# A change to a kernel

A Trainium2 kernel in Tile. Each change is traced through the code before it is run; then its result is given, and at the end why.

## The inputs

From the reference program:

~~~python
D_MODEL = 1024
BATCH = 1
SEQ = 512
DEPTH = 1
EPS = 1e-6
D_FF = 2816
FFN_RES_WEIGHT = 0.5
CONV_DIM = D_MODEL
CONV_K = 3
GLA_HEADS = 4
GLA_DK = D_MODEL // 2 // GLA_HEADS
GLA_DV = D_MODEL // GLA_HEADS
GLA_QK = GLA_HEADS * GLA_DK
GLA_V = GLA_HEADS * GLA_DV
GATE_RANK = 16
GATE_TAU = 16.0
CHUNK = 64
IN_SIZES = (CONV_DIM, CONV_DIM, CONV_DIM, GLA_QK, GLA_QK, GLA_V, GATE_RANK, GLA_V, D_MODEL, D_MODEL)
IN_COLS = sum(IN_SIZES)
SPLIT_POINTS = tuple(int(s) for s in np.cumsum(IN_SIZES)[:-1])
GRID_W = 64
NA_HEADS = 8
NA_HEAD_DIM = 64
NA_WIDTH = NA_HEADS * NA_HEAD_DIM
NA_ROWS = 8
NA_COLS = 16
RET_HEADS = 4
RET_QK_DIM = 64
RET_V_DIM = 2 * RET_QK_DIM
RET_QK_WIDTH = RET_HEADS * RET_QK_DIM
RET_V_WIDTH = RET_HEADS * RET_V_DIM
RET_CHUNK = 128
ROPE_BASE = 10000.0
MIX_WIDTH = NA_WIDTH + RET_V_WIDTH
IN_WIDTH = 3 * NA_WIDTH + 2 * RET_QK_WIDTH + 2 * RET_V_WIDTH
D_FF_2 = 4 * D_MODEL
NEG = -1e30
F32 = jnp.float32
_drawn_inputs = setup_inputs
def setup_inputs(seed=0):
    out = dict(first_inputs(seed))
    for name, value in second_inputs(seed + 1).items():
        if name != "x":
            out[name + "_2"] = value
    return out
def setup_inputs(seed=0):
    import zlib
    import numpy as np
    out = dict(_drawn_inputs(seed))
    spreads = {}
    factors = {'norm_ffn1_g': 3.689,
     'gate_b': 3.791,
     'gla_norm_g': 8.0,
     'norm_ffn2_g': 6.05,
     'na_rpb_2': 127.178,
     'ret_norm_gain_2': 18.836,
     'norm_mix_2': 3.119,
     'norm_mlp_2': 9.711,
     'norm_final_2': 19.085}
    for name, (base, spread) in spreads.items():
        noise = np.random.default_rng([zlib.crc32(name.encode()), seed]).standard_normal(out[name].shape)
        drawn = base * np.exp(spread * noise) if base else spread * noise
        out[name] = __import__('jax').numpy.asarray(drawn.astype(out[name].dtype))
    for name, factor in factors.items():
        out[name] = (out[name] * factor).astype(out[name].dtype)
    return out
~~~

## The kernel

This version passes the check below. Parts that the changes do not touch are left out, as marked.

~~~python
from collections import deque
from contextlib import ExitStack
import numpy as np
import concourse.bass as bass
import concourse.tile as tile
from concourse import mybir
from concourse._compat import with_exitstack
F32 = mybir.dt.float32
F32R = mybir.dt.float32r
I32 = mybir.dt.int32
AF = mybir.ActivationFunctionType
ALU = mybir.AluOpType
AX = mybir.AxisListType
P = 128
S = 512
D = 1024
KD = 8
DFF = 2816
KF = 22
DFF2 = 4096
# ... lines 21 to 31 stand in the diff
        self.tok, self.pre, self.box = tok, pre, box
        step = 2 if tok else 4
        self.chunks = [(k, min(step, kt - k)) for k in range(0, kt, step)]
def timeline(events):
    events = sorted(events, key=lambda e: e[0])
    now = 0
    for at, f in events:
        while now < at:
            now += 1
            yield
        f()
class Core:
    def __init__(self, ctx, tc):
        self.tc = tc
        nc = self.nc = tc.nc
        self.const = ctx.enter_context(tc.tile_pool(name="const", bufs=1))
        self.big = ctx.enter_context(tc.tile_pool(name="big", bufs=1))
        self.stat = ctx.enter_context(tc.tile_pool(name="stat", bufs=10))
        self.small = ctx.enter_context(tc.tile_pool(name="small", bufs=4))
        self.wp = ctx.enter_context(tc.tile_pool(name="wp", bufs=3))
        self.bias = ctx.enter_context(tc.tile_pool(name="bias", bufs=4))
        self.wr = ctx.enter_context(tc.tile_pool(name="wr", bufs=4))
        self.ps = ctx.enter_context(tc.tile_pool(name="ps", bufs=4, space=bass.MemoryType.PSUM))
# ... lines 55 to 61 left out
    def t(self, dt=F32, shape=(P, S)):
        s = self.free_slots.popleft()
        self.low = min(self.low, len(self.free_slots))
        a = self.big.tile(list(shape), dt, tag=f"s{s}", name=f"s{s}")
        self.slot_of[id(a)] = (s, a)
        return a
    def drop(self, *tiles):
        for a in tiles:
            s, _ = self.slot_of.pop(id(a))
            self.free_slots.append(s)
    def sm(self, n, tag, dt=F32):
        return self.small.tile([P, n], dt, tag=tag, name=tag)
    def acc(self):
        return self.ps.tile([P, S], F32, tag="acc", name="acc")
    def ma(self):
        return self.pm.tile([P, S], F32, tag="ma", name="ma")
# ... lines 78 to 84 left out
    def spawn(self, gen):
        self.side.append(gen)
# ... lines 87 to 90 left out
    def load(self, c):
# ... lines 92 to 98 left out
    def split_w(self, c, raw):
        g, k0, nk = c
        n = nk * (512 if g.tok else P * len(g.ops))
        hi = self.wp.tile([P, 1024], F32R, tag="hi", name="hi")
        lo = self.wp.tile([P, 1024], F32R, tag="lo", name="lo")
        self.nc.scalar.activation(hi[:, :n], raw[:, :n], AF.Copy)
        self.nc.vector.tensor_tensor(lo[:, :n], raw[:, :n], hi[:, :n].bitcast(F32), ALU.subtract)
        return hi, lo
    def run(self, load_x, split_x):
# ... lines 108 to 111 left out
        first = ((0,), (1,), (2, 3), (4, 5), (6, 7))
        for j, xs in enumerate(first):
            for m in xs:
                load_x(m)
            if j < 4:
                raws[j] = self.load(chunks[j])
        for j, xs in enumerate(first):
# ... lines 119 to 122 left out
            if j == 2:
                raws[4] = self.load(chunks[4])
        for i, (g, k0, nk) in enumerate(chunks):
            for j in range(i, i + 4):
                if j < len(chunks) and j not in raws:
                    raws[j] = self.load(chunks[j])
# ... lines 129 to 131 left out
            if k0 == 0:
# ... lines 133 to 135 left out
                g.acc = [self.acc() for _ in range(4 if g.tok else len(g.ops))]
            hi, lo = parts[i]
            for kk in range(nk):
                k = k0 + kk
                st, sp = k == 0, k == g.kt - 1
                if g.tok:
                    xh, xl = g.ops[0][k]
                    wh, wl = hi[:, kk * 512:kk * 512 + 512], lo[:, kk * 512:kk * 512 + 512]
                    for b in range(4):
                        a, l = xh[:, b * P:b * P + P], xl[:, b * P:b * P + P]
                        nc.tensor.matmul(g.acc[b], lhsT=a, rhs=wh, start=st, stop=False)
# ... lines 147 to 149 left out
                else:
                    for m, op in enumerate(g.ops):
# ... lines 152 to 155 left out
                        wh, wl = hi[:, o:o + P], lo[:, o:o + P]
                        nc.tensor.matmul(g.acc[m], lhsT=wh, rhs=xh, start=st, stop=False)
# ... lines 158 to 160 left out
            if k0 + nk == g.kt:
                self.done.append(g)
# ... lines 163 to 175 left out
    def col(self, name, m):
        c = GAIN[name] + m
        return self.cst[:, c:c + 1]
    def split(self, src, scale=None):
        nc = self.nc
        hi, lo = self.t(F32R), self.t(F32R)
        if scale is None:
            nc.scalar.activation(hi, src, AF.Copy)
            nc.vector.tensor_tensor(lo, src, hi.bitcast(F32), ALU.subtract)
        else:
            nc.scalar.activation(hi, src, AF.Copy, scale=scale)
            nc.vector.scalar_tensor_tensor(lo, src, scale, hi.bitcast(F32), ALU.mult, ALU.subtract)
        return hi, lo
    def square_sum(self, total, src, scale=1.0, eng=None):
        nc = self.nc
        if total is None:
            total = self.t()
            nc.scalar.activation(total, src, AF.Square, scale=scale)
            return total
        sq = self.t()
        nc.scalar.activation(sq, src, AF.Square, scale=scale)
        (eng or nc.gpsimd).tensor_tensor(total, total, sq, ALU.add)
        self.drop(sq)
        return total
    def rsqrt(self, y, m):
        v = self.nc.vector
        n = y.shape[1]
        i, a = self.sm(n, f"ni{n}", I32), self.sm(n, f"na{n}")
        v.tensor_scalar(i, m.bitcast(I32), 1, None, ALU.logical_shift_right)
        v.tensor_scalar(y.bitcast(I32), i, -1.0, MAGIC, ALU.mult, ALU.add)
        for _ in range(3):
            self.newton(y, m, a)
    def newton(self, y, m, a):
# ... lines 209 to 211 left out
        v.scalar_tensor_tensor(y, a, 1.5, y, ALU.add, ALU.mult)
# ... lines 213 to 216 left out
    def rows(self, y):
        ps = self.ma()
        for b in range(4):
            self.nc.tensor.transpose(ps[:, b * P:b * P + P], y[:, b:b + 1].to_broadcast([P, P]), self.ident)
        return ps
    def spread(self, y):
        r = self.t()
        self.nc.scalar.activation(r, self.rows(y), AF.Copy)
        return r
    def norm(self, box, totals, mode="plain"):
        for _ in range(4):
            yield
        ps = self.ma()
        for n, a in enumerate(totals):
            self.col_sums(ps, 4 * n, a)
        m = self.sm(4, "nm")
        y = self.sm(4, "ny")
        self.nc.vector.tensor_scalar(m, ps[:, 0:4], 1.0 / D, EPS, ALU.mult, ALU.add)
        if mode == "twice":
            m2 = self.sm(8, "nm2")
            self.nc.vector.tensor_scalar(m2[:, 0:4], ps[:, 4:8], 1.0 / D, None, ALU.mult)
        self.drop(*totals)
        self.rsqrt(y, m)
        box["y"] = y
        if mode == "twice":
            z = self.sm(4, "nz")
            v = self.nc.vector
            v.tensor_tensor(m2[:, 4:8], m2[:, 0:4], y, ALU.mult)
            v.tensor_tensor(m2[:, 4:8], m2[:, 4:8], y, ALU.mult)
            m3 = self.sm(4, "nm")
            v.tensor_scalar(m3, m2[:, 4:8], 1.0, EPS, ALU.mult, ALU.add)
            self.rsqrt(z, m3)
            s = self.sm(4, "ns")
            v.tensor_tensor(s, z, y, ALU.mult)
            box["s"] = s
        for _ in range(6 if mode == "twice" else 3):
            yield
        if mode == "twice":
            box["S"] = self.spread(s)
# ... lines 256 to 263 stand in the diff
    v_.tensor_tensor(t, t, y, ALU.mult)
    v_.tensor_tensor(w2, t, t, ALU.mult)
    v_.tensor_scalar(u, w2, 1.0 / 19, 1.0 / 17, ALU.mult, ALU.add)
    for n in (15, 13, 11, 9, 7, 5, 3, 1):
        v_.tensor_tensor(u, u, w2, ALU.mult)
        v_.tensor_scalar(u, u, 1.0 / n, None, ALU.add)
    v_.tensor_tensor(u, u, t, ALU.mult)
# ... lines 271 to 277 stand in the diff
def plan_swiglu(c, w_gu, w_down, x, xs, box, gain, after):
    nc = c.nc
    h = {}
    def gate_up(j):
        def evac(ps):
            r = box["R"]
            s, u = c.t(), c.t()
            nc.vector.tensor_tensor(s, ps[0], r, ALU.mult)
            nc.scalar.activation(s, s, AF.Silu)
            nc.gpsimd.tensor_tensor(s, s, r, ALU.mult)
            nc.vector.tensor_tensor(u, ps[1], s, ALU.mult)
            h[j] = c.split(u)
            c.drop(s, u)
            if j == KF - 1:
                c.drop(r)
                for m in range(KD):
                    c.drop(*xs[m])
        return evac
    def down(g):
        def evac(ps):
            for i in range(2):
                m = 2 * g + i
                nc.vector.scalar_tensor_tensor(x[m], ps[i], 0.5, x[m], ALU.mult, ALU.add)
# ... lines 301 to 305 left out
    for j in range(KF):
        c.plan.append(Group(w_gu[j], KD, [xs, xs], gate_up(j), box=box))
    for g in range(4):
        c.plan.append(Group(w_down[g], KF, [h, h], down(g)))
class Final:
# ... lines 311 to 314 left out
    def __call__(self, m):
# ... lines 316 to 318 left out
        else:
            sq = c.t()
            nc.scalar.activation(sq, self.x[m], AF.Square)
            self.late.append(sq)
# ... lines 323 to 326 left out
    def close(self):
        c, nc, x = self.c, self.c.nc, self.x
        ps = c.ma()
# ... lines 330 to 335 left out
        m, y, a = c.sm(4, "nm"), c.sm(4, "ny"), c.sm(4, "na4")
        nc.vector.tensor_scalar(m, ps[:, 0:4], 1.0 / D, EPS, ALU.mult, ALU.add)
# ... lines 338 to 342 left out
        nc.scalar.activation(rs, r, AF.Copy)
# ... lines 344 to 352 left out
    def __init__(self, c, x, gain, mode="plain"):
        self.c, self.x, self.gain, self.mode = c, x, gain, mode
# ... lines 355 to 363 left out
    def sums(self, m, eng=None):
# ... lines 365 to 370 left out
def plan_mixer(c, w, w_v, w_glr, x, src, gwu, after):
    nc = c.nc
    xs, box = src.xs, src.box
    q, k, v, on, cs, os_, m1, ms, cf = {}, {}, {}, {}, {}, {}, {}, {}, {}
    gl = {}
    B64 = lambda a: a.rearrange("p (n c) -> p n c", c=64)
    wide = lambda a: a.unsqueeze(2).to_broadcast([P, 8, 64])
    def qk(g):
        def evac(ps):
            for i in range(2):
                dst, j, scale = (q, 2 * g + i, P ** -0.5) if g < 2 else (k, 2 * g - 4 + i, 1.0)
                dst[j] = c.t()
                nc.vector.scalar_tensor_tensor(dst[j], ps[i], scale, box["R"], ALU.mult, ALU.mult)
# ... lines 384 to 387 left out
    def values(g):
        def evac(ps):
            for b in range(4):
                v[b, g] = c.t()
                nc.scalar.activation(v[b, g], ps[b], AF.Copy, scale=box["y"][:, b:b + 1])
# ... lines 393 to 395 left out
    def gla():
        v_, a_, p_ = nc.vector, nc.scalar, nc.gpsimd
        one = c.ones[:, 0:1]
        units = [(h, pr) for h in range(4) for pr in range(4)]
        st, live, prep, o = {}, {}, {}, {}
        ysum = c.sm(16, "gm")
        def prep1(h):
            ps = c.ma()
            nc.tensor.matmul(ps, lhsT=gwu[:, h * P:h * P + P], rhs=gl["lr"][0:16, :], start=True, stop=True)
            z, e = c.t(), c.t()
            gb = c.cst[:, C_GB + h:C_GB + h + 1]
            a_.activation(e, ps, AF.Abs, bias=gb)
            v_.tensor_scalar(z, ps, gb, 0.0, ALU.add, ALU.min)
            a_.activation(e, e, AF.Exp, scale=-1.0)
            a_.activation(e, e, AF.Ln, bias=one)
            prep[h] = (z, e)
        def prep2(h):
            z, b = prep[h]
            v_.tensor_tensor(z, z, b, ALU.subtract)
            v_.tensor_tensor_scan(b, c.reset, z, 0.0, ALU.mult, ALU.add)
# ... lines 416 to 419 left out
            a_.activation(ep, z, AF.Exp, scale=1.0 / 16)
            a_.activation(em, z, AF.Exp, scale=-1.0 / 16)
            f = c.sm(28, "gf")
            v_.tensor_copy(f[:, 0:8], ref)
            v_.tensor_tensor(
                f[:, 8:16].rearrange("p (r n) -> p r n", n=2), last.unsqueeze(2).to_broadcast([P, 4, 2]),
# ... lines 426 to 430 left out
            a_.activation(f, f, AF.Exp, scale=1.0 / 16)
            prep[h] = (ep, em, z, b, f)
        def prep3(h):
            ep, em, ks, qi, f = prep[h]
            p_.tensor_tensor(ep, ep, q[h], ALU.mult)
# ... lines 436 to 441 left out
            four = lambda a: a.unsqueeze(2).to_broadcast([P, 4, 64])
# ... lines 443 to 445 left out
            prep[h] = (ep, em, ks, qi, cr, f)
            st[h, 0] = None
            o[h] = (c.t(), c.t())
        def part_a(h, pr):
            qr, kr, ks, qi, cr, f = prep[h]
            s, n = slice(pr * P, pr * P + P), 64 * pr
            ps = c.ma()
            nc.tensor.matmul(ps[:, 0:P], lhsT=kr[:, s], rhs=qr[:, s], start=True, stop=True)
            nc.tensor.matmul(ps[0:64, 64:P], lhsT=cr[:, n:n + 64], rhs=cr[:, 256 + n:320 + n], start=True, stop=True)
            nc.tensor.transpose(ps[:, P:2 * P], ks[:, s], c.ident)
            sc = c.sct[pr % 2]
            kt = c.t(shape=(P, P))
            a_.activation(kt, ps[:, P:2 * P], AF.Copy)
            v_.copy_predicated(sc, c.mask, ps[:, 0:P])
            live[h, pr] = (sc, kt)
        def part_b(h, pr):
            sc, kt = live[h, pr]
            if pr < 3:
                f = prep[h][5]
                vo = 256 * (h % 2)
                ps = c.ma()
                nc.tensor.matmul(ps[:, 0:256], lhsT=kt, rhs=v[pr, h // 2][:, vo:vo + 256], start=True, stop=True)
                new = st[h, pr + 1] = c.t(shape=(P, 256))
                if pr == 0:
                    v_.tensor_copy(new, ps[:, 0:256])
                else:
                    v_.scalar_tensor_tensor(new, st[h, pr], f[:, 24 + pr:25 + pr], ps[:, 0:256], ALU.mult, ALU.add)
            c.drop(kt)
        def part_c(h, pr):
            sc, kt = live.pop((h, pr))
            qi = prep[h][3]
            vv = v[pr, h // 2]
            ps = c.ma()
            s = st.pop((h, pr))
            for d in range(2):
                vo = 256 * (h % 2) + P * d
                out = ps[:, P * d:P * d + P]
                nc.tensor.matmul(out, lhsT=vv[:, vo:vo + P], rhs=sc, start=True, stop=s is None)
                if s is not None:
                    nc.tensor.matmul(
                        out, lhsT=s[:, P * d:P * d + P], rhs=qi[:, pr * P:pr * P + P], start=False, stop=True
                    )
            for d in range(2):
                a_.activation(o[h][d][:, pr * P:pr * P + P], ps[:, P * d:P * d + P], AF.Copy)
            if s is not None:
                c.drop(s)
            if pr == 3:
                c.drop(*prep[h][:5])
        def head_sum(h):
            tot = c.square_sum(None, o[h][0])
            live[h] = c.square_sum(tot, o[h][1])
        def head_mean(h):
            pt = c.ma()
            tot = live.pop(h)
            c.col_sums(pt, 0, tot)
            c.drop(tot)
            v_.tensor_scalar(ysum[:, 4 * h:4 * h + 4], pt[:, 0:4], 1.0 / 256, EPS, ALU.mult, ALU.add)
        def head_roots():
            live["y"] = c.sm(16, "gy")
            c.rsqrt(live["y"], ysum)
# ... lines 506 to 509 left out
        def head_scale(h):
            r = c.spread(live["y"][:, 4 * h:4 * h + 4])
# ... lines 512 to 517 left out
        ev = []
        step = 4
        for h in range(4):
            t0 = 17 + 4 * step * h
            ev += [(t0 - 16, lambda h=h: prep1(h)), (t0 - 12, lambda h=h: prep2(h)), (t0 - 8, lambda h=h: prep3(h))]
            for pr in range(4):
                t = t0 + step * pr
                ev += [
                    (t, lambda h=h, pr=pr: part_a(h, pr)),
                    (t + 3, lambda h=h, pr=pr: part_b(h, pr)),
                    (t + 8, lambda h=h, pr=pr: part_c(h, pr)),
                ]
            t = t0 + 4 * step + 6
            ev += [(t, lambda h=h: head_sum(h)), (t + 5, lambda h=h: head_mean(h))]
        t += 7
        ev += [(t, head_roots), (62, c.log_decay)]
        for h in range(4):
            ev.append((t + 4 + 2 * h, lambda h=h: head_scale(h)))
        return timeline(ev)
    def conv(m):
        def evac(ps):
# ... lines 539 to 544 left out
            nc.vector.scalar_tensor_tensor(y[:, 1:], a[:, :-1], c.col("cw1", m), y[:, 1:], ALU.mult, ALU.add)
            nc.vector.scalar_tensor_tensor(y[:, 2:], a[:, :-2], c.col("cw0", m), y[:, 2:], ALU.mult, ALU.add)
# ... lines 547 to 582 left out
    def merge_gla(j):
        def evac(ps):
# ... lines 585 to 588 left out
            nc.gpsimd.tensor_tensor(s, s, m1[j], ALU.add)
# ... lines 590 to 596 left out
    def proj(g):
        def evac(ps):
            for i in range(2):
                m = 2 * g + i
                nc.vector.tensor_tensor(x[m], ps[i], x[m], ALU.add)
# ... lines 602 to 607 left out
    for g in range(4):
        c.plan.append(Group(w[next(it)], KD, [xs, xs], qk(g), box=box))
    c.plan.append(Group(w_glr, KD, [xs], glr))
    for g in range(2):
        c.plan.append(Group(w_v[g], KD, [xs], values(g), tok=True))
    for g in range(4):
        c.plan.append(Group(w[next(it)], KD, [xs, xs], conv(2 * g)))
        c.plan.append(Group(w[next(it)], KD, [xs, xs], conv(2 * g + 1)))
        c.plan.append(Group(w[next(it)], KD, [xs, xs], conv_out(g)))
    for j in range(KD):
        c.plan.append(Group(w[next(it)], KD, [xs, cs], merge_conv(j)))
    for g in range(4):
        c.plan.append(Group(w[next(it)], KD, [xs, xs], gate_o(g)))
    for j in range(KD):
        c.plan.append(Group(w[next(it)], KD, [xs, os_], merge_gla(j)))
    for g in range(4):
        c.plan.append(Group(w[next(it)], KD, [ms, ms], proj(g)))
MIX_ORDER = (0, 4, 5, 6, 7, 1, 2, 3)
def plan_attention(c, w, w_rv, w_out, x, src, rpbw, dram, after):
    nc = c.nc
    xs, box = src.xs, src.box
    v_, a_, p_ = nc.vector, nc.scalar, nc.gpsimd
    nq, nk, nv, nvt, rr, rv, ms = {}, {}, {}, {}, {}, {}, {}
    st, dw, o, rg = {}, {}, {}, {}
    scaled = set()
    at = {m: i for i, m in enumerate(MIX_ORDER)}
    perm_n = lambda a: a.rearrange("p (r b c) -> p r b c", b=4, c=16)
    perm_p = lambda a: a.rearrange("p (b r c) -> p r b c", b=4, c=16)
    BAND = [0, 8, 24, 32]
    def new_x(m):
        v_.scalar_tensor_tensor(x[m], x[m], c.col("gf", m), box["R"], ALU.mult, ALU.mult)
# ... lines 639 to 670 stand in the diff
            sc = 1.0 if kind == "q" else 0.125
            v_.scalar_tensor_tensor(a, ps[0], sc, box["S"], ALU.mult, ALU.mult)
            v_.scalar_tensor_tensor(b, ps[1], sc, box["S"], ALU.mult, ALU.mult)
            t = c.t()
            cos, sin = st["cos"], st["sin"]
            def first():
                p_.tensor_tensor(t, a, cos, ALU.mult)
                p_.tensor_tensor(u, b, sin, ALU.mult)
            def second():
                v_.tensor_tensor(t, t, u, ALU.subtract)
                p_.tensor_tensor(a, a, sin, ALU.mult)
# ... lines 682 to 692 stand in the diff
            st[kind] = c.spawn(timeline([(0, first), (3, second), (6, third)]))
        return evac
    def ret_values(ps):
        for b in range(4):
            rv[b] = c.t()
            a_.activation(rv[b], ps[b], AF.Copy, scale=box["s"][:, b:b + 1])
        for n in ("dist", "q", "k"):
# ... lines 700 to 734 stand in the diff
        def spreads(h):
            ps = c.ma()
            c.col_sums(ps, 0, sq[h])
            c.drop(sq[h])
            v_.tensor_scalar(sums[:, 4 * h:4 * h + 4], ps[:, 0:4], 1.0 / P, EPS, ALU.mult, ALU.add)
        def roots():
            st["y"] = c.sm(16, "gy")
# ... lines 742 to 748 stand in the diff
            c.drop(r)
            scaled.add(h)
# ... lines 751 to 762 stand in the diff
        return timeline(ev)
    def close(h):
        if h in scaled and h in rg:
            def part():
                ms[at[4 + h]] = c.split(rg[h])
                c.drop(rg[h], o[h])
            p_.tensor_tensor(rg[h], rg[h], o[h], ALU.mult)
            c.spawn(timeline([(2, part)]))
    def ret_gate(g):
        def evac(ps):
            for i in range(2):
                h = 2 * g + i
                rg[h] = c.t()
                v_.tensor_tensor(rg[h], ps[i], box["S"], ALU.mult)
                a_.activation(rg[h], rg[h], AF.Silu)
            if g == 1:
                c.drop(box["S"])
                for m in range(KD):
# ... lines 781 to 784 left out
    def heads(kind):
        def evac(ps):
            for i, (dst, j) in enumerate(kind):
                n, r = perm_n(ps[i]), perm_n(box["S"])
                if dst is nq:
                    nq[j] = c.t()
                    v_.tensor_tensor(perm_p(nq[j]), n, r, ALU.mult)
                elif dst is nk:
                    nk[j] = c.t()
                    v_.tensor_tensor(nk[j], ps[i], box["S"], ALU.mult)
# ... lines 795 to 800 left out
                        v_.tensor_tensor(d, rows(ps[i], b), rows(box["S"], b), ALU.mult)
            if (len(nq), len(nvt)) == (1, 4):
                st["na"] = c.spawn(attend())
            if new_left:
                for _ in range(2):
                    new_x(new_left.pop(0))
        return evac
    new_left = list(range(KD))
    def attend():
        units = [(2 * j + i, p) for j in range(4) for p in range(2) for i in range(2)]
        nc.scalar.preload_act_table_set("natural_log_exp_and_others")
        live, bias, out = {}, {}, {}
# ... lines 813 to 819 left out
        def mask_bias(h):
            b = bias[h].rearrange("p (d r c) -> p d r c", d=3, c=32)
            m = c.nmask.rearrange("p (d c) -> p d c", c=32).unsqueeze(2).to_broadcast([P, 3, 8, 32])
            p_.tensor_tensor(b, b, m, ALU.add)
        def values(half, b):
            ps = c.ma()
            for i in range(2):
                for j in range(2):
                    o = 256 * (b % 2) + P * i
                    nc.tensor.transpose(
                        ps[:, 256 * i + P * j:256 * i + P * j + P], nvt[2 * half + j, b // 2][:, o:o + P], c.ident
                    )
            nv[b, half] = c.t()
            a_.activation(nv[b, half], ps, AF.Copy)
            if b % 2:
                c.drop(nvt[2 * half, b // 2], nvt[2 * half + 1, b // 2])
        def part_a(h, p):
            j, r = h // 2, slice(64 * (h % 2), 64 * (h % 2) + 64)
            ps = c.ma()
            keys = nk[j][r].rearrange("p (r c) -> p r c", c=64)
            for i in range(2):
                b = 2 * p + i
                nc.tensor.matmul(
                    ps[:, 256 * i:256 * i + 256], lhsT=nq[j][r, b * P:b * P + P], rhs=keys[:, :, BAND[b]:BAND[b] + 32],
                    start=True, stop=True,
                )
            e = c.t()
            mx, sm = (c.stat.tile([P, 2], F32, tag=n, name=n) for n in ("mx", "sm"))
            v_.scalar_tensor_tensor(e, ps, 0.125, bias[h][:, 256 * p:256 * p + 512], ALU.mult, ALU.add)
            v_.tensor_reduce(mx, e.rearrange("p (b k) -> p b k", b=2), AX.X, ALU.max, negate=True)
            for i in range(2):
                w = e[:, 256 * i:256 * i + 256]
                a_.activation(w, w, AF.Exp, bias=mx[:, i:i + 1], accum_out=sm[:, i:i + 1])
            live[h, p] = (e, sm)
            if p and h % 2:
                c.drop(nq[j], nk[j])
        def part_b(h, p):
            e, sm = live[h, p]
            v_.reciprocal(sm, sm)
            ps = c.ma()
            for i in range(4):
                nc.tensor.transpose(ps[:, i * P:i * P + P], e[:, i * P:i * P + P], c.ident)
            a_.activation(e, ps, AF.Copy)
        def part_c(h, p):
            e, sm = live.pop((h, p))
            j, d = h // 2, 64 * (h % 2)
            if (h % 2, p) == (0, 0):
                out[j] = c.t()
            ps = c.ma()
            for i in range(2):
                for k in range(2):
                    o = 256 * k + 64 * (h % 4)
                    nc.tensor.matmul(
                        ps[:, 64 * i:64 * i + 64], lhsT=e[:, 256 * i + P * k:256 * i + P * k + P],
                        rhs=nv[2 * p + i, h // 4][:, o:o + 64], start=k == 0, stop=k == 1,
                    )
            c.drop(e)
            v_.tensor_tensor(
                out[j][:, 256 * p:256 * p + 256].rearrange("p (b n) -> p b n", b=2)[:, :, d:d + 64],
                ps[:, 0:P].rearrange("p (b n) -> p b n", b=2), sm.unsqueeze(2).to_broadcast([P, 2, 64]), ALU.mult,
            )
        def part_d(j):
            ps = c.ma()
            for b in range(4):
                nc.tensor.transpose(ps[:, b * P:b * P + P], out[j][:, b * P:b * P + P], c.ident)
            hi, lo = c.t(F32R), c.t(F32R)
            a_.activation(perm_n(hi), perm_p(ps), AF.Copy)
            v_.tensor_tensor(perm_n(lo), perm_p(ps), perm_n(hi.bitcast(F32)), ALU.subtract)
            ms[at[j]] = (hi, lo)
# ... lines 889 to 892 left out
        ev = [(0, lambda: load_bias(0)), (1, lambda: load_bias(1))]
        for b in range(4):
            ev += [(b, lambda b=b: values(0, b)), (NA_HALF + b, lambda b=b: values(1, b))]
        for i, (h, p) in enumerate(units):
            t = NA_FIRST + int(NA_STEP * i)
            if p == 0:
                ev.append((t - 4, lambda h=h: mask_bias(h)))
                if h + 2 < 8:
                    ev.append((t, lambda h=h: load_bias(h + 2)))
            ev += [
                (t, lambda h=h, p=p: part_a(h, p)), (t + 4, lambda h=h, p=p: part_b(h, p)),
                (t + 7, lambda h=h, p=p: part_c(h, p)),
            ]
            if h % 2 and p:
                ev.append((t + 11, lambda h=h: part_d(h // 2)))
        return timeline(ev)
    def proj(g):
        def evac(ps):
            for i in range(2):
                m = 2 * g + i
                v_.tensor_tensor(x[m], ps[i], x[m], ALU.add)
# ... lines 914 to 919 left out
    def begin():
        st["dist"] = c.spawn(distances())
    c.plan.append(Group(w[0], KD, x2, rotary("q"), pre=begin, box=box))
    c.plan.append(Group(w[1], KD, x2, rotary("k"), box=box))
    c.plan.append(Group(w_rv, KD, [xs], ret_values, tok=True))
    kinds = [[(nq, 0), (nk, 0)], [(nvt, 0), (nvt, 1)], [(nq, 1), (nk, 1)], [(nq, 2), (nk, 2)], [(nvt, 2), (nvt, 3)], [(nq, 3), (nk, 3)]]
    for i, kind in enumerate(kinds):
        c.plan.append(Group(w[2 + i], KD, x2, heads(kind)))
    for g in range(2):
        c.plan.append(Group(w[8 + g], KD, x2, ret_gate(g)))
    for g in range(4):
        c.plan.append(Group(w_out[g], KD, [ms, ms], proj(g)))
def plan_mlp(c, w_up, w_down, x, src, after):
# ... lines 933 to 935 left out
    for half in range(2):
        h = {}
        def up(g, h=h, half=half):
# ... lines 939 to 950 left out
        def down(g, h=h, half=half):
            def evac(ps):
                for i in range(2):
                    m = 2 * g + i
                    nc.vector.tensor_tensor(x[m], ps[i], x[m], ALU.add)
# ... lines 956 to 959 left out
                        after(m)
            return evac
        for g in range(HT // 2):
            c.plan.append(Group(w_up[half * (HT // 2) + g], KD, [xs, xs], up(g), box=box))
        for g in range(4):
            c.plan.append(Group(w_down[4 * half + g], HT, [h, h], down(g)))
@with_exitstack
def layers_kernel(
    ctx: ExitStack, tc: tile.TileContext, xt, cst, ident, mask, nmask, gwu, rpbw, cos, sin, dist,
    f1_gu, f1_dn, mix_w, mix_v, mix_glr, f2_gu, f2_dn, at_w, at_rv, at_out, up, dn, out,
):
    nc = tc.nc
    ctx.enter_context(tc.manual_schedule())
    c = Core(ctx, tc)
    c.cst = c.const.tile([P, C_N], F32, name="cst")
    c.ident = c.const.tile([P, P], F32, name="ident")
    c.ones = c.const.tile([P, P], F32, name="ones")
    c.mask = c.const.tile([P, P], I32, name="mask")
# ... lines 978 to 985 stand in the diff
    nc.scalar.preload_act_table(AF.Silu)
    nc.sync.dma_start(out=c.cst, in_=cst)
    x = {m: c.t() for m in range(KD)}
    nc.vector.memset(c.ones, 1.0)
    nc.gpsimd.memset(c.reset, 1.0)
    nc.gpsimd.memset(c.reset.rearrange("p (n c) -> p n c", c=P)[:, :, 0:1], 0.0)
    for t in c.sct:
        nc.gpsimd.memset(t, 0.0)
    nc.vector.tensor_tensor(c.gfm, c.cst[:, GAIN["gf"]:GAIN["gf"] + 8], c.cst[:, GAIN["gm2"]:GAIN["gm2"] + 8], ALU.mult)
    n1 = Next(c, x, "g1")
    n1.box["gen"] = c.spawn(timeline([(m // 2 + 1, lambda m=m: n1.sums(m, nc.vector)) for m in range(KD)]))
    n2 = Next(c, x, "gm")
    plan_swiglu(c, f1_gu, f1_dn, x, n1.xs, n1.box, "gm", n2)
    n3 = Next(c, x, "g3")
    plan_mixer(c, mix_w, mix_v, mix_glr, x, n2, gw, n3)
    n4 = Next(c, x, "gf", "twice")
    plan_swiglu(c, f2_gu, f2_dn, x, n3.xs, n3.box, "gf", n4)
    n5 = Next(c, x, "gp")
    plan_attention(
        c, at_w, at_rv, at_out, x, n4, rpbw, {"cos": cos, "sin": sin, "dist": dist}, n5
    )
    fin = Final(c, x, out)
    plan_mlp(c, up, dn, x, n5, fin)
    def load_x(m):
        nc.sync.dma_start(out=x[m], in_=xt[m])
        if m == KD - 1:
            for t, src in ((c.ident, ident), (c.mask, mask), (c.nmask, nmask), (gw, gwu)):
                nc.sync.dma_start(out=t, in_=src)
    warm = c.ma()
    for _ in range(8):
        nc.tensor.matmul(warm[:, 0:P], lhsT=c.ones, rhs=c.ones, start=True, stop=True)
    c.run(load_x, n1.divide)
    fin.close()
def _pack(w, cols, wide=256, rows=None):
    k = w.shape[0] // P
    g = len(cols) // wide
    return np.ascontiguousarray(w[:, cols].reshape(k, P, g, wide).transpose(2, 1, 0, 3))
def _tiles(*starts):
    return np.concatenate([np.arange(s, s + P) for s in starts])
def _layout(i):
    f = {n: np.asarray(a) for n, a in i.items()}
    col8 = lambda a: a.reshape(-1, P).T
    a = {}
    a["xt"] = f["x"][0].T.reshape(KD, P, S)
    dec = np.concatenate([f["ret_decay_fwd_2"][0], f["ret_decay_bwd_2"][0]])
    a["cst"] = np.concatenate(
        [col8(v) for v in (
# ... lines 1033 to 1039 stand in the diff
    cols = np.arange(64)
    start = np.clip(cols - 8, 0, 48)
    nm = np.zeros((P, 3, 32), np.float32)
    for n, (b, band) in enumerate(((0, 0), (1, 8), (3, 32))):
        for qc in range(16):
            kc = band + np.arange(32)
            s = start[b * 16 + qc]
            nm[qc::16, n, (kc < s) | (kc >= s + 16)] = -1e30
    a["nmask"] = nm.reshape(P, 96)
    a["gwu"] = f["gate_w_up"][0]
    rpb = f["na_rpb_2"][0]
    wide = np.zeros((8, 15, 80), np.float32)
    wide[:, :, 16:47] = rpb
    win = np.zeros((16, 8, 3, 15, 32), np.float32)
    for qc in range(16):
        for n in range(3):
            o = 16 + 15 - 8 * n - qc
            win[qc, :, n] = wide[:, :, o:o + 32]
    a["rpbw"] = win.reshape(16, 8, 3, 480)
    inv = np.float32(1) / (np.float32(10000) ** (np.arange(0, 64, 2, dtype=np.float32) / np.float32(64)))
# ... lines 1060 to 1066 stand in the diff
        a[f"f{n}_dn"] = _pack(f[f"ffn{n}_w_down"][0], np.arange(D))
    w = f["w_in"][0]
    cb, cc, cu, q, k, v, lr, r, ga, gb = np.cumsum([0, D, D, D, 512, 512, D, 16, D, D]).tolist()
    parts = [_pack(w, np.concatenate([np.arange(q, q + 512), np.arange(k, k + 512)]))]
    for m in range(0, KD, 2):
        parts.append(_pack(w, _tiles(
            cc + m * P, cu + m * P, cc + m * P + P, cu + m * P + P, cb + m * P, cb + m * P + P)))
    def pairs(start, other):
        two = np.concatenate([w[:, start:start + D], other], axis=1)
        return _pack(two, np.concatenate([_tiles(j * P, D + j * P) for j in range(KD)]))
    parts.append(pairs(ga, f["w_out_conv"][0]))
    parts.append(_pack(w, np.arange(r, r + D)))
    parts.append(pairs(gb, f["w_out_gla"][0]))
    parts.append(_pack(f["w_o"][0], np.arange(D)))
    a["mix_w"] = np.concatenate(parts)
    a["mix_v"] = _pack(w, np.arange(v, v + D), 512)
    lrw = np.zeros((D, P), np.float32)
    lrw[:, :16] = w[:, lr:lr + 16]
    a["mix_glr"] = _pack(lrw, np.arange(P), P)[0]
    w = f["w_in_2"][0]
    rot = np.concatenate([np.arange(h * 64 + o, h * 64 + o + 32) for o in (0, 32) for h in range(4)])
    heads = _tiles(0, 512, 1024, 1152, 128, 640, 256, 768, 1280, 1408, 384, 896)
    a["at_w"] = _pack(w, np.concatenate([1536 + rot, 1792 + rot, heads, np.arange(2560, 3072)]))
    a["at_rv"] = _pack(w, np.arange(2048, 2560), 512)[0]
    a["at_out"] = _pack(f["w_out_2"][0], np.arange(D))[:, :, list(MIX_ORDER)]
    a["up"] = _pack(f["w_up_2"][0], np.arange(DFF2))
    wd = f["w_down_2"][0]
    a["dn"] = np.concatenate([_pack(wd[:DFF2 // 2], np.arange(D)), _pack(wd[DFF2 // 2:], np.arange(D))])
    return {n: np.ascontiguousarray(v) for n, v in a.items()}
_INS = [
    "xt", "cst", "ident", "mask", "nmask", "gwu", "rpbw", "cos", "sin", "dist", "f1_gu", "f1_dn", "mix_w",
    "mix_v", "mix_glr", "f2_gu", "f2_dn", "at_w", "at_rv", "at_out", "up", "dn",
]
_OUT = ((KD, P, S), "float32")
def kernel(**inputs):
# ... lines 1102 to 1106 left out
    for name in _INS:
        arr = laid[name]
        arrays[f"in_{name}_dram"] = arr
        args.append(nc.dram_tensor(f"in_{name}_dram", arr.shape, mybir.dt.from_np(arr.dtype), kind="ExternalInput").ap())
    args.append(nc.dram_tensor("out_0_dram", _OUT[0], mybir.dt.from_np(np.dtype(_OUT[1])), kind="ExternalOutput").ap())
# ... lines 1112 to 1114 left out
    return np.ascontiguousarray(r.results[0]["out_0_dram"].reshape(D, S).T)[None]
~~~

## The check

Each version is built for the chip and then run in the instruction-level simulator with its race detector on. The run must end, and the outputs must be finite and agree with the reference within bounds. A version can fail by a data race, a semaphore race, a deadlock, NaN or inf, wrong values, a read of memory that it has not written, or a refusal by the build. The simulator fills memory that was never written with NaN and refuses most reads of bytes that still belong to an earlier tile. Tile gives a tile its slot at its first write; tiles of one tag take their slots in the order in which the code first writes them, while other ready work may be reordered; a deadlock over slots is found when the kernel is built.

## Change 1, to the kernel above

~~~diff
--- before.py
+++ after.py
@@ -21,11 +21,11 @@
 EPS = 1e-6
 MAGIC = float(0x5F3759DF)
 NSLOT = 72
-RET_STEP, NA_FIRST, NA_STEP, NA_HALF = 1.5, 6, 2.25, 25
+RET_STEP, NA_FIRST, NA_STEP, NA_HALF = 4, 6, 2.25, 25
 GAIN = {
     n: i * 8 for i, n in enumerate(["g1", "gm", "g3", "gf", "gm2", "gp", "gl", "gn", "cw0", "cw1", "cw2"])
 }
-C_GB, C_RG, C_DEC, C_N = 88, 92, 96, 104
+C_GB, C_RG, C_DEC, C_N = 88, 92, 96, 108
 class Group:
     def __init__(self, w, kt, ops, evac, tok=False, pre=None, box=None):
         self.w, self.kt, self.ops, self.evac = w, kt, ops, evac
@@ -256,8 +256,8 @@
         box["R"] = self.spread(y)
 def log_decay(c):
     v_, a_ = c.nc.vector, c.nc.scalar
-    z = c.cst[:, C_DEC:C_DEC + 8]
-    y, w2, t, u = (c.sm(8, f"lg{i}") for i in range(4))
+    z = c.cst[:, C_DEC:C_DEC + 12]
+    y, w2, t, u = (c.sm(12, f"lg{i}") for i in range(4))
     a_.activation(y, z, AF.Exp)
     v_.tensor_scalar(t, y, -1.0, 2.0, ALU.mult, ALU.add)
     v_.reciprocal(t, t)
@@ -271,7 +271,7 @@
     v_.tensor_scalar(c.lg, u, -2.0, None, ALU.mult)
     v_.tensor_scalar(t, y, -1.0, 1.0, ALU.mult, ALU.add)
     a_.activation(w2, t, AF.Ln)
-    near = c.sm(8, "lgi", I32)
+    near = c.sm(12, "lgi", I32)
     v_.tensor_scalar(near, y, 0.5, None, ALU.is_gt)
     v_.copy_predicated(c.lg, near, w2)
     v_.tensor_scalar(c.nlg, c.lg, -1.0, None, ALU.mult)
@@ -639,32 +639,27 @@
         if m == KD - 1:
             c.drop(box["R"])
     def distances():
-        d = {}
         lg = c.lg
         def load():
-            st["cos"], st["sin"] = c.t(), c.t()
+            st["cos"], st["sin"], st["pos"] = c.t(), c.t(), c.t()
             nc.sync.dma_start(out=st["cos"], in_=dram["cos"])
             nc.sync.dma_start(out=st["sin"], in_=dram["sin"])
-            d[0], d[1] = c.t(), c.t()
-            nc.sync.dma_start(out=d[0], in_=dram["dist"][:, 0:512])
-            nc.sync.dma_start(out=d[1], in_=dram["dist"][:, 384:896])
+            nc.sync.dma_start(out=st["pos"][:, 0:384], in_=dram["dist"])
             nc.scalar.preload_act_table_set("natural_log_exp_and_others")
-        def terms(h, i):
-            u, e = c.t(), c.t()
-            a_.activation(u, d[i], AF.Relu, scale=c.nlg[:, h:h + 1])
-            a_.activation(e, d[i], AF.Relu, scale=lg[:, 4 + h:5 + h])
-            p_.tensor_tensor(e, e, u, ALU.add)
-            c.drop(u)
-            dw[h, i] = e
-        def expo(h, i):
-            a_.activation(dw[h, i], dw[h, i], AF.Exp, scale=-1.0)
-            if (h, i) == (3, 1):
-                c.drop(d[0], d[1])
-        ev = [(0, load)]
-        for n in range(8):
-            h, i = divmod(n, 2)
-            ev += [(4 + 3 * n, lambda h=h, i=i: terms(h, i)), (8 + 3 * n, lambda h=h, i=i: expo(h, i))]
-        return timeline(ev)
+        def terms(h):
+            e, d = c.t(), st["pos"][:, 256:384]
+            a_.activation(e[:, 0:256], st["pos"][:, 0:256], AF.Exp, scale=lg[:, 8 + h:9 + h])
+            a_.activation(e[:, 256:384], d, AF.Relu, scale=c.nlg[:, h:h + 1])
+            a_.activation(e[:, 384:512], d, AF.Relu, scale=lg[:, 4 + h:5 + h])
+            p_.tensor_tensor(e[:, 256:384], e[:, 256:384], e[:, 384:512], ALU.add)
+            dw[h] = e
+        def expo():
+            for h in range(4):
+                a_.activation(dw[h][:, 256:384], dw[h][:, 256:384], AF.Exp, scale=-1.0)
+            st["g"] = c.sm(4, "gd")
+            a_.activation(st["g"], lg[:, 8:12], AF.Exp, scale=float(P))
+            c.drop(st["pos"])
+        return timeline([(0, load), (16, expo)] + [(4 + 2 * h, lambda h=h: terms(h)) for h in range(4)])
     def rotary(kind):
         def evac(ps):
             a, b, u = c.t(), c.t(), c.t()
@@ -682,11 +677,11 @@
                 p_.tensor_tensor(b, b, cos, ALU.mult)
             def third():
                 v_.tensor_tensor(a, a, b, ALU.add)
-                dst = rr[kind] = [c.t(), c.t()]
+                rr[kind] = [c.t() for _ in range(4)]
                 for h in range(4):
-                    d, r = dst[h // 2], 64 * (h % 2)
-                    nc.sync.dma_start(out=d[r:r + 32, :], in_=t[32 * h:32 * h + 32, :])
-                    nc.sync.dma_start(out=d[r + 32:r + 64, :], in_=a[32 * h:32 * h + 32, :])
+                    for r in (0, 64):
+                        nc.sync.dma_start(out=rr[kind][h][r:r + 32, :], in_=t[32 * h:32 * h + 32, :])
+                        nc.sync.dma_start(out=rr[kind][h][r + 32:r + 64, :], in_=a[32 * h:32 * h + 32, :])
                 c.drop(t, a, b, u)
                 if kind == "k":
                     c.drop(cos, sin)
@@ -700,35 +695,61 @@
             c.finish(st[n])
         st["ret"] = c.spawn(retain())
     def retain():
-        sds, sq = {}, {}
+        sq, live, state = {}, {}, {}
         sums = c.sm(16, "gm")
-        def part_a(h, j):
-            r = slice(64 * (h % 2), 64 * (h % 2) + 64)
+        lo, hi = slice(0, 64), slice(64, P)
+        each = lambda a: a.rearrange("p (n c) -> p n c", n=4)
+        all4 = lambda a: a.unsqueeze(1).to_broadcast([P, 4, P])
+        def prep(h):
+            q, k, w = rr["q"][h], rr["k"][h], dw[h]
+            qx, kz = c.t(), c.t()
+            p_.tensor_tensor(each(kz), each(k), all4(w[:, 128:256]), ALU.mult)
+            p_.tensor_tensor(each(qx), each(q), all4(w[:, 0:128]), ALU.mult)
+            live[h] = (qx, kz)
+        def part_a(h):
+            q, k, w = rr["q"][h], rr["k"][h], dw[h]
+            qx, kz = live[h]
+            ps, pt = c.ma(), c.ma()
+            for n in range(4):
+                s = slice(n * P, n * P + P)
+                nc.tensor.matmul(ps[:, s], lhsT=k[lo, s], rhs=q[lo, s], start=True, stop=True)
+            for n in range(4):
+                s = slice(n * P, n * P + P)
+                nc.tensor.transpose(pt[:, s], kz[:, s], c.ident)
+            sd, kt = c.t(), c.t()
+            v_.tensor_tensor(each(sd), each(ps), all4(w[:, 256:384]), ALU.mult)
+            a_.activation(kt, pt, AF.Copy)
+            c.drop(q, k, kz, w)
+            live[h] = (qx, sd, kt)
+        def part_b(h):
+            qx, sd, kt = live[h]
             ps = c.ma()
-            nc.tensor.matmul(ps, lhsT=rr["k"][h // 2][r, j * P:j * P + P], rhs=rr["q"][h // 2][r, :], start=True, stop=True)
-            sd = c.t()
-            lo, hi = dw[h, 0], dw[h, 1]
-            n = j * P
-            if j < 3:
-                v_.tensor_tensor(sd[:, n:], ps[:, n:], hi[:, 0:512 - n], ALU.mult)
-            if j == 3:
-                v_.tensor_tensor(sd, ps, lo, ALU.mult)
-            elif j:
-                v_.tensor_tensor(sd[:, 0:n], ps[:, 0:n], lo[:, 384 - n:384], ALU.mult)
-            sds[h, j] = sd
-            if j == 3:
-                c.drop(lo, hi)
+            v = lambda n: slice(n * P, n * P + P)
+            for n in range(4):
+                nc.tensor.matmul(ps[:, v(n)], lhsT=kt[:, v(n)], rhs=rv[n][:, h * P:h * P + P], start=True, stop=True)
+            z = state[h] = c.t()
+            g = st["g"][:, h:h + 1]
+            a_.activation(z[lo, v(1)], ps[lo, v(0)], AF.Copy)
+            a_.activation(z[hi, v(2)], ps[hi, v(3)], AF.Copy)
+            for n in (1, 2):
+                for r, new, old, kv in ((lo, n + 1, n, n), (hi, 2 - n, 3 - n, 3 - n)):
+                    v_.scalar_tensor_tensor(z[r, v(new)], z[r, v(old)], g[r], ps[r, v(kv)], ALU.mult, ALU.add)
+            c.drop(kt)
         def centre(b):
             m = c.sm(4, "nm")
             r = rv[b].rearrange("p (h e) -> p h e", h=4)
             v_.tensor_reduce(m, r, AX.X, ALU.add, negate=True)
             v_.scalar_tensor_tensor(r, m.unsqueeze(2).to_broadcast([P, 4, P]), 1.0 / P, r, ALU.mult, ALU.add)
-        def part_b(h):
+        def part_c(h):
+            qx, sd, kt = live.pop(h)
+            z = state.pop(h)
             ps = c.ma()
-            for j in range(4):
-                sd = sds.pop((h, j))
-                nc.tensor.matmul(ps, lhsT=rv[j][:, h * P:h * P + P], rhs=sd, start=j == 0, stop=j == 3)
-                c.drop(sd)
+            for n in range(4):
+                s = slice(n * P, n * P + P)
+                r = hi if n == 0 else lo if n == 3 else slice(0, P)
+                nc.tensor.matmul(ps[:, s], lhsT=rv[n][:, h * P:h * P + P], rhs=sd[:, s], start=True, stop=False)
+                nc.tensor.matmul(ps[:, s], lhsT=z[r, s], rhs=qx[r, s], start=False, stop=True)
+            c.drop(qx, sd, z)
             o[h] = c.t()
             a_.activation(o[h], ps, AF.Copy)
             sq[h] = c.square_sum(None, o[h])
@@ -742,7 +763,6 @@
             c.rsqrt(st["y"], sums)
             for b in range(4):
                 c.drop(rv[b])
-            c.drop(*rr["q"], *rr["k"])
         def scale(h):
             r = c.spread(st["y"][:, 4 * h:4 * h + 4])
             v_.scalar_tensor_tensor(o[h], o[h], c.cst[:, C_RG + h:C_RG + h + 1], r, ALU.mult, ALU.mult)
@@ -751,12 +771,13 @@
             close(h)
         ev = []
         for h in range(4):
-            for j in range(4):
-                t = int(RET_STEP * (4 * h + j))
-                ev.append((t, lambda h=h, j=j: part_a(h, j)))
-            ev += [(t + 5, lambda h=h: part_b(h)), (t + 9, lambda h=h: spreads(h))]
+            t = RET_STEP * h
+            ev += [
+                (t, lambda h=h: prep(h)), (t + 4, lambda h=h: part_a(h)), (t + 7, lambda h=h: part_b(h)),
+                (t + 10, lambda h=h: part_c(h)), (t + 14, lambda h=h: spreads(h)),
+            ]
         ev += [(b, lambda b=b: centre(b)) for b in range(4)]
-        t += 10
+        t += 15
         ev.append((t, roots))
         for h in range(4):
             ev.append((t + 4 + 2 * h, lambda h=h: scale(h)))
@@ -978,8 +999,8 @@
     c.nmask = c.const.tile([P, 96], F32, name="nmask")
     c.sct = [c.const.tile([P, P], F32, name=f"sct{i}") for i in range(2)]
     c.gfm = c.const.tile([P, 8], F32, name="gfm")
-    c.lg = c.const.tile([P, 8], F32, name="lg")
-    c.nlg = c.const.tile([P, 8], F32, name="nlg")
+    c.lg = c.const.tile([P, 12], F32, name="lg")
+    c.nlg = c.const.tile([P, 12], F32, name="nlg")
     c.log_decay = lambda: log_decay(c)
     c.reset = c.const.tile([P, S], F32, name="reset")
     gw = c.const.tile([16, S], F32, name="gw")
@@ -1033,7 +1054,7 @@
             f["norm_ffn1_g"], f["norm_mix_g"], f["norm_ffn2_g"], f["final_norm_g"], f["norm_mix_2"],
             f["norm_mlp_2"], f["gla_norm_g"], f["norm_final_2"], f["conv_w"][0, 0], f["conv_w"][0, 1],
             f["conv_w"][0, 2], f["gate_b"], f["ret_norm_gain_2"],
-        )] + [np.broadcast_to(dec, (P, 8))], axis=1)
+        )] + [np.broadcast_to(dec, (P, 8)), np.repeat(dec.reshape(2, 4), P // 2, axis=0)], axis=1)
     t = np.arange(P)
     a["ident"] = np.eye(P, dtype=np.float32)
     a["mask"] = (t[:, None] <= t[None]).astype(np.int32)
@@ -1060,7 +1081,10 @@
     ang = np.arange(S, dtype=np.float32)[:, None] * inv[None]
     a["cos"] = np.tile(np.cos(ang).T, (4, 1))
     a["sin"] = np.tile(np.sin(ang).T, (4, 1))
-    a["dist"] = (np.arange(896)[None] - 384 - t[:, None]).astype(np.float32)
+    up, down = np.broadcast_to(t, (64, P)), np.broadcast_to(P - 1 - t, (64, P))
+    two = lambda first, second: np.concatenate([first, second])
+    a["dist"] = np.concatenate(
+        [two(up + 1, down + 1), two(down, up), t[None] - t[:, None]], axis=1).astype(np.float32)
     gu = np.concatenate([_tiles(j * P, DFF + j * P) for j in range(KF)])
     for n in (1, 2):
         a[f"f{n}_gu"] = _pack(f[f"ffn{n}_w_gu"][0], gu)
~~~

### Trace

1. Hunks in order.
- `RET_STEP` goes from 1.5 to 4. `C_N` goes from 104 to 108, so `cst` gains columns 104:108.
- `log_decay`: `z`, `lg0..3` and `lgi` widen from 8 to 12 columns.
- `distances`: one tile `pos` (384 columns loaded) replaces `d[0]`, `d[1]`. There is one `dw[h]` per head and a new small tile `gd`.
- `third`: four tiles per kind, each head's 64 rows written at partitions 0:64 and again at 64:128.
- `retain`: new `prep`, `part_a`, `part_b`, `part_c`, using `ma` PSUM tiles, `big` slots and 64-partition matmul operands.
- `roots`: the drop of `rr` goes.
- Events are retimed.
- `c.lg` and `c.nlg` widen to 12.
- Host: four new decay columns, and `dist` becomes [128, 384].

2. Constants. `np.repeat(dec.reshape(2, 4), 64, axis=0)` is [128, 4], forward on rows 0:64 and backward on rows 64:128. Columns total 96 + 8 + 4 = 108 = `C_N`. `log_decay` is elementwise and writes all 12 columns of `lg` and `nlg`. Growth is a few hundred bytes.

3. `distances`. `dist` is 128 + 128 + 128 = 384 columns, matching `pos[:, 0:384]`, and `terms` reads only 0:384. Events sort to load 0, terms 4, 6, 8, 10, expo 16. With γ = exp(lg), query index c and key index m:
- `e[:, 0:128]` is γf^(c+1) on `lo` and γb^(128−c) on `hi`.
- `e[:, 128:256]` is γf^(127−m) on `lo` and γb^m on `hi`.
- The third block has d = c − m. Since lg < 0, Relu(−lgf·d) + Relu(lgb·d) followed by exp(−·) gives γf^d for d > 0, γb^(−d) for d < 0 and 1 at 0. The removed `terms` used the same expression on column minus row.
- `gd` is γ^128 per half.

All exponents are non-positive, so nothing overflows. `c.finish` on "dist", "q" and "k" precedes `spawn(retain())`, so every name exists.

4. `third`. For h = 0..3 and r = 0, 64, the DMAs write r:r+32 from `t` and r+32:r+64 from `a`, so all 128 partitions are written. The sources are dropped after the 16 DMAs are traced. Each `q`, `k` is dropped once in `part_a`, which replaces the removed drop.

5. Do the values agree? `kt[:, v(n)]` is [key m, 128], so `ps[:, v(n)]` holds forward KV_n on `lo` and backward KV_n on `hi`.
- Copies: z[lo,1] = KV0 and z[hi,2] = KV3.
- n = 1: z[lo,2] = g·z[lo,1] + KV1, z[hi,1] = g·z[hi,2] + KV2.
- n = 2: z[lo,3] = g·z[lo,2] + KV2, z[hi,0] = g·z[hi,1] + KV1.

Forward, chunk n−1 to n: 127 − m + c + 1 = 128 + c − m, the true distance. Backward, chunk n+1 to n: m + 128 − c, also true. Each skipped chunk adds 128 through `g`. The algebra matches the dense mask. `centre(b)` at t = 0..3 precedes the first `rv` read at t = 7.

6. Is unwritten `z` read? z[lo,0] and z[hi,3] are never written. `r = hi if n == 0 else lo if n == 3 else slice(0, P)` skips exactly these. Blocks 1 and 2 are written in both halves.

7. Operand legality. `prep` runs on GpSimd with SBUF operands only. In the `scalar_tensor_tensor`, `z[r]`, `g[r]` and `ps[r]` all start at partition 0 or all at 64, with one PSUM input. In `part_c`, `z[r, s]` and `qx[r, s]` start at the same partition, and each output is 128 columns. `sd` takes one PSUM tensor and one SBUF broadcast.

8. Accumulation flags in `part_c`. For each n, `start=True` clears the bank's bits and writes block n. The next matmul adds onto block n before block n+1 starts. Earlier blocks are finished and keep their data, so the sums hold.

9. Slots. `part_a` holds two `ma` tiles at once. The `bufs` of `pm` is in the lines left out. Both tiles' readers follow in the same function and depend only on earlier traced work, so even one slot lets `pt` wait for the `sd` multiply without a cycle.
`big` use near the start of `retain` was `rr` 4 + `dw` 8 = 12. Now it is `rr` 8 + `dw` 4 = 12. By t = 4, `qx` and `kz` for two heads add 4 and `sd`, `kt` add 2, against about 4 or 5 live `sd` before, and then 4 are dropped per head. The total against `NSLOT = 72` cannot be formed from the printed lines, but the peak moves by only a tile or two.

10. ScalarE and VectorE on one bank in `part_b`. ScalarE reads ps[lo,0] and ps[hi,3], and VectorE reads ps[lo,1]. The first VectorE op reads z[lo,1], so it waits for the first copy by data. The second copy touches quadrants 2 and 3, while that op touches quadrants 0 and 1. The Trainium skill, "PSUM — Partial Sum Buffer", measures different quadrants of one bank as clean. The `hi` op reads z[hi,2] and so follows the second copy. No overlap remains.

11. TensorE neighbours in `part_c`, all in the single bank `ps`, all four quadrants. The row ranges in issue order are:
- n = 0: 0:128, then 64:128
- n = 1: 0:128, 0:128
- n = 2: 0:128, 0:128
- n = 3: 0:128, then 0:64

The same page says two TensorE writes from different row tiles of one tiling mode into one bank × quadrant collide. Tile gives two TensorE instructions queue order only, so does this arise? The two half-row matmuls, rows 64:128 at n = 0 and rows 0:64 at n = 3, are different row tiles of the 64-row mode. Five full-row matmuls stand between them.
The Trainium skill, "TensorE: Matmul & The Clock Gate", states that matmuls start and end in program order and that overlap comes from differing row groups. Each full-row matmul shares rows with both half tiles, so the two halves cannot be in flight together. Each adjacent pair (full then half, half then full) shares row groups and is not two tiles of one mode. The stated hazard is therefore not met, though a stricter detector that flags any change of row tile within a bank would stop here.

12. Other neighbours. In `part_a` the four score matmuls all use rows 0:64 into `ps`, and the transposes go to the separate live tile `pt`. In `part_b` all matmuls use full rows. The last matmul of `part_c` (rows 0:64) may be followed by an attention matmul on rows 64:128, which writes another `ma` tile. Reuse of the same slot waits for the `o[h]` copy.

13. Weighing. No certain fault appears: indices, decay algebra, first writes and flags all close. The riskiest new access is `matmul(ps[:, s], lhsT=z[r, s], rhs=qx[r, s], start=False, stop=True)`. The choice of `r` keeps it off unwritten bytes, and the full-row `start=True` matmuls separate the `hi` and `lo` tiles. The remaining possibilities are a bank conflict reported there, then exhaustion of `big` slots. The forecast is a pass.

Verdict before the run: it passes the check (chance of passing: 66 in 100).

### Result

The version failed with a data race.

~~~text
PsumBankConflict: PSUM bank conflict (core 0): PE WRITE(ma_9214) and the earlier PE WRITE(ma_9214) both use PSUM bank 5, partitions 0-31, and nothing orders them: the earlier instruction is PE instruction #5784 and engine PE is only synchronized with PE instructions through #5756. PSUM collision: two Tensor Engine matmuls from different row tiles (stationary operands at SBUF partitions 64 and 0, tiling mode 64x128) write the same PSUM bank quadrant (partitions 0-127 and 0-127) without ordering. The PE array runs different row tiles of one tiling mode concurrently; on trn2 this is NRT error 1004 (PSUM_COLLISION) at 4 or more fp32 columns per matmul and silently wrong sums at 1-2 columns.
Prior Instruction I-9216 :  PE Matmult wait:S[DVE_49]>=778 out=[dt.float32@ma_9214_set:[[512, 128], [1, 128]]] in=[dt.float32@s62_9070_set+32768:[[512, 64], [1, 128]], dt.float32@s68_9157_set+32768:[[512, 64], [1, 128]]] start_tensor_calc=False stop_tensor_calc=True tile_size=(64, 128) tile_position=(64, 0) 
Current Instruction I-9222 :  PE Matmult out=[dt.float32@ma_9214_set+384:[[512, 128], [1, 128]]] in=[dt.float32@s62_9070_set+384:[[512, 64], [1, 128]], dt.float32@s68_9157_set+384:[[512, 64], [1, 128]]] start_tensor_calc=False stop_tensor_calc=True tile_size=(64, 128) tile_position=(0, 0)  update:S[PE_49]+=20
~~~

## Trying a fix

Step 11 raised this hazard but let the full-row matmuls between stand as separation. In `part_c`, `r` is `hi` at n = 0 and `lo` at n = 3. The message shows both: I-9216 at tile_position (64, 0) and I-9222 at (0, 0), tile size 64x128, both writing `ma_9214` in bank 5. The five matmuls between them are on PE too, and queue order does not order row tiles. PE is synchronized with itself only through #5756, short of the earlier instruction, #5784. The line that sets it off is `r = hi if n == 0 else lo if n == 3 else slice(0, P)`. A repair has to remove the mix of row tiles in the bank. Zeros in z[lo, v(0)] and z[hi, v(3)] let all four state matmuls use 128 rows, with no extra bank. The score matmuls in `part_a` all use `lo`, so they need nothing.

~~~diff
--- before.py
+++ after.py
@@ -729,4 +729,6 @@
                 nc.tensor.matmul(ps[:, v(n)], lhsT=kt[:, v(n)], rhs=rv[n][:, h * P:h * P + P], start=True, stop=True)
             z = state[h] = c.t()
+            v_.memset(z[lo, v(0)], 0.0)
+            v_.memset(z[hi, v(3)], 0.0)
             g = st["g"][:, h:h + 1]
             a_.activation(z[lo, v(1)], ps[lo, v(0)], AF.Copy)
@@ -747,7 +749,6 @@
             for n in range(4):
                 s = slice(n * P, n * P + P)
-                r = hi if n == 0 else lo if n == 3 else slice(0, P)
                 nc.tensor.matmul(ps[:, s], lhsT=rv[n][:, h * P:h * P + P], rhs=sd[:, s], start=True, stop=False)
-                nc.tensor.matmul(ps[:, s], lhsT=z[r, s], rhs=qx[r, s], start=False, stop=True)
+                nc.tensor.matmul(ps[:, s], lhsT=z[:, s], rhs=qx[:, s], start=False, stop=True)
             c.drop(qx, sd, z)
             o[h] = c.t()
~~~

Every matmul of `part_c` now uses all 128 rows, so no two row tiles meet in its bank. The eight blocks of `z` are all written, and `qx` is written whole, so the zero halves add exactly zero. No tile or slot is added; two VectorE memsets per head now come first in `z`. What remains is a fault later in the run that the conflict hid, most likely in values or slots, which step 5's algebra makes unlikely. Chance of passing: 84 in 100.

The patched version passed the check.

The patched version passes, so the bank conflict is gone and no second fault lay behind it; it was not run on a chip. The patch cures the fault: the state matmuls of `part_c` now share one row tile. It gives up only the change's skip of the empty halves, which become two memsets per head and zero products. The printed retention code shows no other place to mend. The try's "has to" is too strict: a real wait between the two half-row matmuls would also meet the rule. Step 5's algebra speaks for the values alone, and step 9 left the slots open.

## Why change 1 failed

The rule stands in the Trainium skill, "PSUM — Partial Sum Buffer": different row tiles may not write one bank at the same time, and software must synchronize them. Disjoint columns do not help. Before the change each `ps` of the retention's printed matmuls was written from a single row tile: one head's half, or all rows. The collision is real on trn2; whether these two writes overlap on a chip was not run.

The trace in hindsight. Step 11 found the exact pair, counted the five matmuls between them correctly, and then dismissed it: "Each full-row matmul shares rows with both half tiles, so the two halves cannot be in flight together."

It assumed that a full-row matmul acts as a barrier. The TensorE page cited there gives start and end in program order, ties the row-group condition to LDWEIGHTS overlap, and says that one matmul's drain overlaps the next one's fill. None of that is a wait between the two half tiles, so the collision rule cited in the same step applied. Step 13 repeated the assumption.

Step 9 overcounts: at t = 4 the stable sort runs `part_a(0)` before `prep(1)`, so 12 + 2 + 2 = 16 of the tiles that it counts are live there, not 18. The slot exhaustion that step 13 left open did not appear: the patched version makes the same `c.t()` calls at the same steps and passed.

To carry over. When a change puts matmuls on different row tiles of one tiling mode, such as operands on partitions 0:64 and 64:128, check whether both write the same PSUM bank and quadrant. If they do, look for a real wait between them, and do not count queue order or intervening full-row matmuls as one.
